# A change to a kernel

A Trainium2 kernel in raw Bass. Each change is traced through the code before it is run; then its result is given, and at the end why.

## The inputs

From the reference program:

~~~python
D_MODEL = 1024
BATCH = 1
SEQ = 512
DEPTH = 2
GRID_W = 64
CTX_LEN = 256
HEAD_DIM = 64
A_HEADS = 8
A_KV_HEADS = 2
B_HEADS = 8
Q_BLOCK = 128
NA_ROWS_MAX = 8
NA_COLS = 16
ROPE_THETA = 10000.0
GLA_HEADS = 4
GLA_DK = D_MODEL // 2
GLA_DV = D_MODEL
GLA_GATE_RANK = 16
GLA_GATE_NORM = 16.0
GLA_CHUNK = 64
N_EXPERTS = 16
EC_CAPACITY = 2
EXPERT_FF = 1024
N_EVEN = (DEPTH + 1) // 2
N_ODD = DEPTH // 2
ATTN_SIZES = (A_HEADS * HEAD_DIM, A_KV_HEADS * HEAD_DIM, A_KV_HEADS * HEAD_DIM, B_HEADS * HEAD_DIM, B_HEADS * HEAD_DIM, B_HEADS * HEAD_DIM)
ATTN_HEADS = (A_HEADS, A_KV_HEADS, A_KV_HEADS, B_HEADS, B_HEADS, B_HEADS)
ATTN_IN = A_HEADS * HEAD_DIM + 2 * A_KV_HEADS * HEAD_DIM + 3 * B_HEADS * HEAD_DIM
ATTN_MIX = (A_HEADS + B_HEADS) * HEAD_DIM
GLA_SIZES = (GLA_DK, GLA_DK, GLA_DV, GLA_DV, GLA_GATE_RANK, GLA_GATE_RANK)
GLA_IN = 2 * GLA_DK + 2 * GLA_DV + 2 * GLA_GATE_RANK
EPS = 1e-6
kernel_name = 'hybrid_gqa_natten_gla_ecmoe_prefix'
~~~

The reference program's inputs, by name, type and shape:

~~~text
x: float32 [1, 512, 1024]
c: float32 [1, 1024]
ctx: float32 [1, 256, 1024]
c_ctx: float32 [1024]
ada_w: float32 [2, 1024, 6144]
ada_b: float32 [2, 6144]
norm1_g: float32 [2, 1024]
norm2_g: float32 [2, 1024]
attn_w_in: float32 [1, 1024, 2304]
attn_w_out: float32 [1, 1024, 1024]
a_q_norm: float32 [1, 64]
a_k_norm: float32 [1, 64]
b_q_norm: float32 [1, 64]
b_k_norm: float32 [1, 64]
na_rpb: float32 [1, 8, 15, 31]
gla_w_in: float32 [1, 1024, 3104]
gla_gk_w_f: float32 [1, 16, 512]
gla_gk_b_f: float32 [1, 512]
gla_gk_w_b: float32 [1, 16, 512]
gla_gk_b_b: float32 [1, 512]
gla_o_norm: float32 [1, 256]
gla_w_out: float32 [1, 1024, 1024]
moe_router: float32 [2, 1024, 16]
moe_w_gate: float32 [2, 16, 1024, 1024]
moe_w_up: float32 [2, 16, 1024, 1024]
moe_w_down: float32 [2, 16, 1024, 1024]
~~~

## The kernel

This version passes the check below. Parts that the changes do not touch are left out, as marked.

~~~python
from collections import namedtuple
from contextlib import ExitStack
import numpy as np
import concourse.bass as bass
from concourse import mybir
F32R = mybir.dt.float32r
WBUF = 3
F32 = mybir.dt.float32
U32 = mybir.dt.uint32
I32 = mybir.dt.int32
ALU = mybir.AluOpType
ACT = mybir.ActivationFunctionType
# ... lines 13 to 15 left out
P = 128
D = 1024
KD = D // P
LAT, CTX = 512, 256
TOK = LAT + CTX
LT, CT = LAT // P, CTX // P
TT = LT + CT
# ... lines 23 to 33 left out
BW = 512
SLOTS = 6
SLOT = 4096
NSH = DR - 1
C_ID, C_ROPE, C_MASKF, C_MASKB, C_RESET = 0, 128, 128 + LT * 128, 256 + LT * 128, 384 + LT * 128
# ... lines 39 to 61 left out
def build(nc, A, out, stop=None):
    ctx = ExitStack()
    with ctx:
        def sb(name, shape, dt=F32):
            return ctx.enter_context(nc.sbuf_tensor(name, shape, dt))
        def sem(name):
            return ctx.enter_context(nc.semaphore(name))
        H = sb("H", [P, TT, D])
        RING = sb("RING", [P, SLOTS, SLOT])
        CONST = sb("CONST", [P, C_ALL])
        VCOL = sb("VCOL", [P, 2, 88])
        SC = sb("SC", [P, KD, 2])
        SCT = sb("SCT", [P, 2, KD, 2])
        MCOL = sb("MCOL", [P, 2, 48, 2])
# ... lines 76 to 83 left out
        STAT = sb("STAT", [P, 320])
        PS = ctx.enter_context(nc.psum_tensor("PS", [P, 8 * BW], F32))
        def bank(b, n=1):
            return PS[:, b * BW:(b + n) * BW]
        ident = CONST[:, C_ID:C_ID + P]
# ... lines 89 to 92 left out
        passed = sem("passed")
# ... lines 94 to 101 left out
        place, filled = {}, [0] * SLOTS
# ... lines 103 to 105 left out
        slot_full = [sem(f"slot_full{s}") for s in range(SLOTS)]
        slot_free = [sem(f"slot_free{s}") for s in range(SLOTS)]
        consts_loaded, small_loaded = sem("consts_loaded"), sem("small_loaded")
        engine_done = {k: sem(f"phase_done_{k}") for k in ("pe", "dve", "act", "pool")}
        def slot(name, k=KD):
            return RING[:, place[name][0], :].rearrange("p (k n) -> p k n", k=k)
        def wait_full(eng, name):
            s, n = place[name]
            eng.wait_ge(slot_full[s], 16 * (n + 1))
# ... lines 115 to 135 left out
        def free(name):
            return slot_free[place[name][0]]
# ... lines 138 to 141 left out
        def end(eng, me):
            eng.drain().then_inc(engine_done[me], 1)
        h_loaded = sem("h_loaded")
        bias_copied = sem("bias_copied")
        bias_loaded = sem("bias_loaded")
        bias_masked = sem("bias_masked")
        vec_loaded = sem("vec_loaded")
        bias_flipped, bias_evac_dve, bias_evac_act = sem("bias_flipped"), sem("bias_evac_dve"), sem("bias_evac_act")
        out_stored = sem("out_stored")
        dve_step, act_step, pool_step = sem("dve_step"), sem("act_step"), sem("pool_step")
        cond_ready, cond_exp = sem("cond_ready"), sem("cond_exp")
        steps = {"dve": 0, "act": 0, "pool": 0}
        def dve_after(ins):
            steps["dve"] += 1
            ins.then_inc(dve_step, 1)
            nc.vector.wait_ge(dve_step, steps["dve"])
        def act_after(ins):
            steps["act"] += 1
            ins.then_inc(act_step, 1)
            nc.scalar.wait_ge(act_step, steps["act"])
        def pool_after(ins):
            steps["pool"] += 1
            ins.then_inc(pool_step, 1)
            nc.gpsimd.wait_ge(pool_step, steps["pool"])
        def group(tag, *names):
            return named(**{n: sem(f"{n}_{tag}") for n in names})
        def uses(sems, counts):
            sems = sems._asdict()
            out, before = [], {k: 0 for k in sems}
            for c in counts:
# ... lines 172 to 178 stand in the diff
                  stored1=8 * t * w) for t, w in ((TT, 0), (TT, 1), (TT, 0), (LT, 1))])))
        prj = group("prj", "product", "squares", "inverse", "rstd", "v_out", "scaled", "stage",
                    "turned", "evac")
        att = group("att", "scores", "biased", "negmax", "probs", "normal", "turned", "evac_act",
                    "evac_dve", "mixed", "evac_mix")
        outp = uses(group("out", "gate_turned", "gate_act", "product", "added"),
                    [dict(gate_turned=1, gate_act=1, product=t, added=t) for t in (TT, LT)])
        routing = ("logits", "shifted", "exps", "aff", "turned", "packed", "routed", "gate_turned", "gate_act")
        rt = uses(group("route", *routing), [dict.fromkeys(routing, 1)] * 2)
        once = ("silu", "hidden", "h_turned", "routes", "idx_next", "ht_high", "ht_low", "y_act", "y_dve")
        ahead = ("x_turned", "xt_act", "xt_dve", "xt_high", "xt_low")
        moe = uses(group("moe", "zeroed", "gathered", "scattered", "readback0", "readback1", "added", *once, *ahead,
# ... lines 191 to 193 left out
        gp = group("gp", "product", "evac_act", "z_out", "gate_x", "gate_abs", "gate_exp", "gate_ln", "cum", "raw")
        gs = group("gs", "e_pos", "e_neg", "diff", "e_diff", "qdec", "kinv", "kst", "kturned", "kst_out",
                   "s0", "s0_out", "a_done", "a_out", "upd", "state", "o_done", "o_out")
        mg = group("mg", "squares", "inverse", "rstd", "scaled", "turned", "evac")
        block = ctx.enter_context(nc.Block())
        wout_a2 = sem("wout_a2")
        wz_loaded = sem("wz_loaded")
        acc_cleared = [sem(f"moe_sum_cleared{l}") for l in range(2)]
# ... lines 202 to 205 left out
        with ExitStack() as shared:
            UT = shared.enter_context(nc.sbuf_tensor("UT", [P, KD, TOK], F32))
            XR = shared.enter_context(nc.sbuf_tensor("XR", [P, 9984], F32))
        WSPLIT = sb("WSPLIT", [P, WBUF, 2, D], F32R)
        sb("XR_below", [P, 9984 - 4 * KD * NPAD])
        XSPLIT = sb("XSPLIT", [P, 2, KD, NPAD], F32R)
        HSPLIT = sb("HSPLIT", [P, 2, KD, NPAD], F32R)
        def xr(at, *shape):
            n = int(np.prod(shape))
            assert at + n <= 9984
            v = XR[:, at:at + n]
# ... lines 217 to 228 stand in the diff
        def qk(j, n=1):
            return QK_A[:, j:j + n] if j < 5 else QK_B[:, j - 5:j - 5 + n]
        BIAS = RING[:, 0:2, :].rearrange("p s n -> p (s n)")[:, 0:B_H * NSH * GRID_W]
        BIAS_N = B_H * NSH * GRID_W // BW
        PROB = xr(3840, 3, TOK)
        PROBT = xr(3840 + 3 * TOK, 2, TOK)
        SQ = xr(3840, 2, BW)
        STAGE = xr(3840 + 1024, 2, BW)
        ROT = xr(3840 + 2048, BW)
        STAGE2 = xr(3840 + 2560, 2, BW)
# ... lines 239 to 244 left out
        GV = ring012[:, 0:TT * D].rearrange("p (t n) -> p t n", t=TT)
        OG = ring012[:, TT * D:(TT + LT) * D].rearrange("p (t n) -> p t n", t=LT)
        GQ = ring012[:, (TT + LT) * D:].rearrange("p (j n) -> p j n", j=G_H)
        GK = xr(0, G_H, TOK)
        CUM = [xr(3072, G_H, TOK), xr(6144, G_H, TOK)]
        GLN, ZT = MROW[:, 0, 0:TOK], MROW[0:48, 1, 0:TOK]
        GO = UT[:, :, :].rearrange("p k t -> p (k t)")[:, 0:LT * D].rearrange("p (t n) -> p t n", t=LT)
        OT = RING[:, 4, :].rearrange("p (k t) -> p k t", k=KD)
        gates = [(d, j) for d in range(2) for j in range(G_H)]
        def lane(d):
            r = RING[:, 3 + d, :]
            return named(QZ=r[:, 0:1024], TMP=r[:, 1024:1792], KI=r[:, 1792:2304], KS=r[:, 2304:3072],
                         AT=r[:, 3072:3584], S=r[:, 3584:4096].rearrange("p (b e) -> p b e", b=2),
                         DEC=STAT[:, 80 + 8 * d:88 + 8 * d],
# ... lines 259 to 265 left out
        def by_slice(row):
            return row.rearrange("p (x k) -> p k x", k=KD)
        MSR = STAT[:, 0:16]
        PH = STAT[:, 16:64]
        SM = STAT[:, 64:80]
        xhat = xr(0, TT, D)
# ... lines 272 to 278 stand in the diff
                    sp.wait_ge(slot_free[s], n)
                sp.dma_start(slot(name) if dst is None else dst, src).then_inc(slot_full[s], 16)
            def load_ada(l, c):
                load(("ada", l, c), A["ada_w"][l].rearrange("(p k) n -> p k n", p=P)[:, :, c * BW:(c + 1) * BW])
            def after_phase(n):
                for done in engine_done.values():
                    sp.wait_ge(done, n)
            def load_experts(l, ready):
                w3 = [A[w][l].rearrange("e (p k) n -> p e k n", p=P)
                      for w in ("moe_w_gate", "moe_w_up", "moe_w_down")]
                def half_matrix(s, e):
                    return w3[s // 2][:, bass.ds(e, 1) if not isinstance(e, int) else slice(e, e + 1),
                                      4 * (s % 2):4 * (s % 2) + 4, :].rearrange("p e k n -> p (e k) n")
                for s, wait in ready:
                    wait()
                    sp.wait_ge(slot_free[s], place[("moe", l, 0, s)][1])
                    sp.dma_start(RING[:, s, :].rearrange("p (k n) -> p k n", k=4), half_matrix(s, 0)).then_inc(slot_full[s], 16)
                def refill(slots, e):
                    for s in slots:
                        sp.wait_ge(slot_free[s], e + place[("moe", l, 0, s)][1])
                        sp.dma_start(RING[:, s, :].rearrange("p (k n) -> p k n", k=4), half_matrix(s, e)
                                     ).then_inc(slot_full[s], 16)
                refill(range(4), 1)
                with sp.Fori(2, E) as e:
                    refill(range(4), e)
                    refill(range(4, 6), e - 1)
                refill(range(4, 6), E - 1)
            def load_win(c):
                lo, hi = c * BW, min((c + 1) * BW, ATTN_IN)
                load(("win", c), A["attn_w_in"][0].rearrange("(p k) n -> p k n", p=P)[:, :, lo:hi],
# ... lines 309 to 314 stand in the diff
            for c in (0, 1):
                load_win(c)
            for i, c in enumerate(range(4, 12)):
                load_ada(0, c)
                if i in (1, 3, 5):
                    load_win(2 + i // 2)
            load_ada(1, 0)
            after_phase(3)
            sp.wait_ge(bias_copied, 48)
            for half in range(2):
                for h in range(B_H):
                    src = bass.AP(RPB.tensor, 96 + h * DR * DC + (1 - half) * DC + NA_COLS - GRID_W,
# ... lines 327 to 333 stand in the diff
            for a, arrived in enumerate((slot_full[place[("wout", 0, 0)][0]], wout_a2)):
# ... lines 335 to 341 stand in the diff
            load_experts(0, [(s, {0: lambda: sp.wait_ge(att.biased, B_H * LT),
                                  3: lambda: after_phase(4)}.get(s, lambda: None)) for s in (0, 1, 3, 4, 2, 5)])
            w = A["gla_w_in"][0].rearrange("(p k) n -> p k n", p=P)
            for c in range(6):
                load(("gla", c), w[:, :, c * BW:(c + 1) * BW])
            after_phase(11)
            for h in range(2):
                load(("wout", 1, h), A["gla_w_out"][0][h * 512:(h + 1) * 512, :].rearrange("(k p) n -> p k n", p=P),
                     slot(("wout", 1, h), 4))
            load_experts(1, [(s, {0: lambda: after_phase(12),
                                  4: lambda: after_phase(13)}.get(s, lambda: None)) for s in (0, 1, 2, 5, 3, 4)])
            after_phase(15)
            sp.dma_start(out.rearrange("(t p) d -> p t d", p=P), H[:, 0:LT, :]).then_inc(out_stored, 16)
            sp.wait_ge(out_stored, 16)
        @block.tensor
# ... lines 357 to 379 stand in the diff
                def logits(t):
                    pe.wait_ge(s.evac_act, s.n.evac_act + t + 1)
                    pe.wait_ge(s.evac_dve, s.n.evac_dve + t + 1)
                    for k in range(KD):
                        last = mm(bank(4)[:, t * E:(t + 1) * E], UT[:, k, t * P:(t + 1) * P], RW[:, l, k, :],
                                  start=(k == 0), stop=(k == KD - 1))
                    if t == tiles - 1:
                        last.then_inc(rt[l].logits, 1)
                for t in range(tiles):
# ... lines 389 to 392 left out
                    for k in range(KD):
                        last = nc.tensor.transpose(bank(2 * (t % 2) + k // 4)[:, (k % 4) * P:(k % 4 + 1) * P],
                                                   xhat[:, t, k::KD], ident)
                    last.then_inc(s.turned, 1)
# ... lines 397 to 400 left out
            def gate_rows(s, l, vec, b0):
                for w in range(2):
                    for k in range(KD):
                        last = mm(bank(b0 + 2 * w + k // 4)[:, (k % 4) * P:(k % 4 + 1) * P],
                                  MCOL[:, l, vec * KD + k, w:w + 1].to_broadcast([P, P]), ident, start=True, stop=True)
                last.then_inc(s.gate_turned, 1)
            def out_projection(l, tiles, MIXT):
# ... lines 408 to 413 left out
                for t in range(tiles):
# ... lines 415 to 421 left out
                    last.then_inc(s.product, 1)
                pe.drain().then_inc(free(("wout", l, 0)), 1)
                pe.drain().then_inc(free(("wout", l, 1)), 1)
            def route(l, tiles):
# ... lines 426 to 430 left out
                last.then_inc(s.turned, 1)
# ... lines 432 to 438 left out
            def experts(l):
# ... lines 440 to 446 left out
                def product(e, i, sl, k, first, out, X):
                    if k == 3:
                        pe.wait_ge(slot_free[sl], place[("moe", l, 0, sl)][1] + 1 + (e if sl < 4 else e - 1))
                    else:
                        pe.wait_ge(s.low, s.n.low + parts_done(e, i))
                    w, kk = WSPLIT[:, buffer_of(e, i)], (sl % 2) * 4 + k
# ... lines 453 to 457 left out
                def step(e):
                    first, final = isinstance(e, int) and e == 0, isinstance(e, int) and e == E
                    for i, sl, k, _ in slices(e):
# ... lines 461 to 473 left out
                        product(e, i, sl, k, first, (0, 2, 4)[sl // 2], XSPLIT if sl < 4 else HSPLIT)
# ... lines 475 to 481 left out
                turn_rows(XG, s.x_turned)
                pe.wait_ge(s.padded, s.n.padded + 1)
                step(0)
                step(1)
                with pe.Fori(2, E) as e:
                    step(e)
                step(E)
# ... lines 489 to 495 stand in the diff
            norm_turn(0, 0, TT)
            end(pe, "pe")
            begin(pe, "pe", 2)
            units = [(c, t) for c in range(5) for t in range(TT)]
            def turn_heads(u):
                c, t = units[u]
# ... lines 502 to 507 left out
                for cols in ((0, 1, 2, 3), (0, 2, 3), (0, 1, 2, 3), (0, 1))[c]:
                    last = nc.tensor.transpose(bank(4 + u % 2)[:, cols * P:(cols + 1) * P],
                                               src[:, cols * P:(cols + 1) * P], ident)
                last.then_inc(prj.turned, 1)
            for u, (c, t) in enumerate(units):
                w = min(BW, ATTN_IN - c * BW)
# ... lines 514 to 518 left out
                for k in range(KD):
                    last = mm(bank(u % 4)[:, 0:w], UT[:, k, t * P:(t + 1) * P], slot(("win", c))[:, k, 0:w],
                              start=(k == 0), stop=(k == KD - 1))
                last.then_inc(prj.product, 1)
                if t == TT - 1:
                    pe.drain().then_inc(free(("win", c)), 1)
# ... lines 525 to 529 left out
            def attend(first, N):
                for i in range(first, N + 3):
                    if i < N:
# ... lines 533 to 540 left out
                        mm(bank(b0 + 1)[:, 0:CTX], q, key[:, LAT:TOK], start=True, stop=True).then_inc(att.scores, 1)
                        ada((3, i))
                    j = i - 2
                    if first <= j < N:
# ... lines 545 to 552 left out
                        last.then_inc(att.turned, 1)
# ... lines 554 to 600 left out
            for c in range(2):
                wait_full(pe, ("gla", c))
                for j in range(G_H):
                    for lo, hi in ((0, LAT), (LAT, TOK))[:1 + c]:
# ... lines 605 to 608 left out
                        last.then_inc(gp.product, 1)
                pe.drain().then_inc(free(("gla", c)), 1)
            for lo, hi in ((0, LAT), (LAT, TOK)):
# ... lines 612 to 614 left out
                last.then_inc(gp.product, 1)
            for c in range(2, 6):
                wait_full(pe, ("gla", c))
                for t in range(TT if c < 4 else LT):
# ... lines 619 to 622 left out
                    last.then_inc(gp.product, 1)
                pe.drain().then_inc(free(("gla", c)), 1)
# ... lines 625 to 636 left out
            for h in range(G_H):
# ... lines 638 to 667 left out
                for i in range(2 * LT):
                    for d in range(2):
# ... lines 670 to 684 left out
                        if i < 2 * LT - 1:
                            half = slice(eo * CHUNK, (eo + 1) * CHUNK)
                            mm(bank(b0 + 2)[:, 256:512], L.KS[half, t * P:(t + 1) * P],
# ... lines 688 to 690 left out
            for t in range(LT):
# ... lines 692 to 694 left out
                for k in range(KD):
                    last = nc.tensor.transpose(bank(2 * (t % 2) + k // 4)[:, (k % 4) * P:(k % 4 + 1) * P],
                                               GO[:, t, k * P:(k + 1) * P], ident)
                last.then_inc(mg.turned, 1)
# ... lines 699 to 703 left out
            norm_turn(1, 1, LT)
            route(1, LT)
            end(pe, "pe")
            begin(pe, "pe", 14)
            experts(1)
            end(pe, "pe")
        @block.vector
# ... lines 711 to 721 stand in the diff
                            dve.wait_ge(ada_s.cols, 6 * l + i + 1)
                            at = 48 + KD * (i // 3)
                            v.scalar_tensor_tensor(out=ACOL[:, l, i // 3], in0=MCOL[:, l, i * KD:(i + 1) * KD, :], scalar=1.0,
                                                   in1=VCOL[:, l, at:at + KD].unsqueeze(2).to_broadcast([P, KD, 2]),
                                                   op0=ALU.add, op1=ALU.mult)
            def norm(l, w, tiles):
                s = norm_s[(l, w)]
                dve.wait_ge(s.sumsq, s.n.sumsq + tiles)
                dve_after(v.tensor_scalar(MSR[:, 0:tiles], STAT[:, 304:304 + tiles], 1.0 / D, EPS, ALU.mult, ALU.add))
                v.reciprocal(STAT[:, 8:8 + tiles], MSR[:, 0:tiles]).then_inc(s.inverse, 1)
                dve.wait_ge(s.rstd, s.n.rstd + 1)
                for t in range(tiles + 1):
                    if t < tiles:
                        v.tensor_scalar(xhat[:, t, :], H[:, t, :], MSR[:, t:t + 1], None, ALU.mult).then_inc(s.xhat, 1)
                    if t:
                        u = t - 1
                        dve.wait_ge(s.turned, s.n.turned + u + 1)
                        st = 0 if u < LT else 1
                        for k in range(4, KD):
                            last = v.tensor_scalar(UT[:, k, u * P:(u + 1) * P],
                                                   bank(2 * (u % 2) + 1)[:, (k - 4) * P:(k - 3) * P],
                                                   ACOL[:, l, w, k, st:st + 1], MCOL[:, l, 3 * w * KD + k, st:st + 1],
                                                   ALU.mult, ALU.add)
                        last.then_inc(s.evac_dve, 1)
            def residual(l, tiles):
# ... lines 747 to 751 left out
                for t in range(tiles):
                    dve.wait_ge(s.product, s.n.product + t + 1)
# ... lines 754 to 756 left out
                    v.engine_nop().then_inc(s.added, 1)
            def route(l, tiles):
# ... lines 759 to 776 left out
                v.engine_nop().then_inc(s.aff, 1)
                dve.wait_ge(s.turned, s.n.turned + 1)
# ... lines 779 to 792 left out
                v.engine_nop().then_inc(s.packed, 1)
# ... lines 794 to 798 left out
            def experts(l):
# ... lines 800 to 803 left out
                v.engine_nop().then_inc(s.zeroed, 1)
# ... lines 805 to 809 left out
                v.engine_nop().then_inc(s.padded, 1)
# ... lines 811 to 825 left out
                def weigh(e):
                    dve.wait_ge(s.routes, s.n.routes + e + 1)
                    dve.wait_ge(s.used, s.n.used + first_slice(e + 2))
                    v.tensor_scalar(Y[0:n, BW:D], bank(5)[0:n], GCUR[0:n, :], None, ALU.mult).then_inc(s.y_dve, 1)
                def step(e):
# ... lines 831 to 835 left out
                    for i, sl, k, _ in slices(e):
# ... lines 837 to 849 left out
                        if i == (GU - 1 if first else GU + 2):
                            dve.wait_ge(s.silu, s.n.silu + e + 1)
                            dve.wait_ge(s.used, s.n.used + first_slice(e) + GU)
                            v.tensor_tensor(HID[0:n], SIL[0:n], bank(2, 2)[0:n], ALU.mult).then_inc(s.hidden, 1)
# ... lines 854 to 859 left out
                weigh(E - 1)
                buf = xr(0, 2, D)
                dve.wait_ge(rt[l].gate_act, rt[l].n.gate_act + 1)
                for t in range(TT if l == 0 else LT):
                    dve.wait_ge((s.readback0, s.readback1)[t % 2], s.n.readback0 + 16 * (t // 2 + 1))
                    b = buf[:, t % 2, :]
# ... lines 866 to 871 stand in the diff
            v.tensor_tensor(SC[:, :, :], SCT[:, 0], cv, ALU.mult).then_inc(cond_ready, 1)
            dve.wait_ge(consts_loaded, ACT_CONSTS)
# ... lines 874 to 880 stand in the diff
            norm(0, 0, TT)
            end(dve, "dve")
            begin(dve, "dve", 2)
            for u, (c, t) in enumerate([(c, t) for c in range(5) for t in range(TT)]):
                if c == 4:
                    dve.wait_ge(prj.product, u + 1)
                    v.engine_nop().then_inc(prj.scaled, 1)
                    ada((2, u))
# ... lines 889 to 892 left out
                dve_after(v.tensor_reduce(ph[:, 0:8], SQ[:, u % 2, :].rearrange("p (h d) -> p h d", d=HD), X_AXIS, ALU.add))
                dve_after(v.tensor_scalar(ph[:, 8:16], ph[:, 0:8], 1.0 / HD, EPS, ALU.mult, ALU.add))
                v.reciprocal(ph[:, 16:24], ph[:, 8:16]).then_inc(prj.inverse, 1)
                dve.wait_ge(prj.rstd, u + 1)
                if u >= 2:
                    dve.wait_ge(prj.turned, u - 1)
                st = STAGE[:, u % 2, :]
                last = v.tensor_tensor(st.rearrange("p (h d) -> p h d", d=HD), ps.rearrange("p (h d) -> p h d", d=HD),
                                       ph[:, 0:8].unsqueeze(2).to_broadcast([P, 8, HD]), ALU.mult)
# ... lines 902 to 935 left out
                v.engine_nop().then_inc(prj.stage, 1)
# ... lines 937 to 939 left out
            def softmax(first, N):
                nbias = 0
                for i in range(first, N + 3):
                    if i < N:
# ... lines 944 to 947 left out
                        if u.biased:
                            nbias += 1
                            lo = (u.head * NSH + (ROWS - 2 - 2 * u.t)) * GRID_W
                            v.tensor_tensor(bank(b0), bank(b0), BIAS[:, lo:lo + LAT], ALU.add).then_inc(att.biased, 1)
# ... lines 952 to 958 left out
                    if first <= j < N:
# ... lines 960 to 963 left out
                        v.tensor_scalar(pr, pr, SM[:, 9:10], None, ALU.mult).then_inc(att.normal, 1)
# ... lines 965 to 968 left out
                    if first <= j < N:
                        dve.wait_ge(att.turned, j + 1)
# ... lines 971 to 974 left out
            for i in range(0, BIAS_N, 2):
                dve.wait_ge(bias_flipped, i + 1)
                v.tensor_copy(BIAS[:, i * BW:(i + 1) * BW], bank(i % 4)).then_inc(bias_evac_dve, 1)
# ... lines 978 to 998 left out
            for i, (d, j) in enumerate(gates):
                dve.wait_ge(gp.gate_abs, i + 1)
                bcol = VCOL[:, 1, 80 + 4 * d + j:81 + 4 * d + j]
                v.tensor_scalar(GTMP, bank(4 + 2 * (i % 2), 2)[:, 0:TOK], bcol, 0.0, ALU.add, ALU.min).then_inc(gp.gate_x, 1)
# ... lines 1003 to 1012 left out
                v.engine_nop().then_inc(gp.cum, 1)
# ... lines 1014 to 1018 left out
            for h in range(G_H):
                for d in range(2):
# ... lines 1021 to 1035 left out
                    v.engine_nop().then_inc(gs.qdec, 1)
# ... lines 1037 to 1043 left out
                    v.tensor_tensor(L.KI, L.KI, GK[:, h, 0:LAT], ALU.mult).then_inc(gs.kinv, 1)
                    dve.wait_ge(gs.e_diff, n + 1)
                    v.tensor_tensor(L.KS, L.TMP, GK[:, h, :], ALU.mult).then_inc(gs.kst, 1)
                for d in range(2):
# ... lines 1048 to 1056 left out
                    v.engine_nop().then_inc(gs.a_out, 1)
                for i in range(2 * LT):
                    for d in range(2):
                        L = lanes[d]
                        if i < 2 * LT - 1:
# ... lines 1062 to 1067 left out
                            v.scalar_tensor_tensor(out=L.S[:, (i + 1) % 2, :], in0=L.S[:, i % 2, :],
                                                   scalar=L.DEC[:, c:c + 1], in1=bank(4 * d + 2)[:, 256:512],
                                                   op0=ALU.mult, op1=ALU.add).then_inc(gs.state, 1)
                        if i % 2:
# ... lines 1072 to 1079 left out
                            else:
                                dve.wait_ge(gs.o_out, k - 1)
                                v.tensor_tensor(o, o, ob, ALU.add).then_inc(gs.o_out, 1)
            end(dve, "dve")
            begin(dve, "dve", 11)
            st = STAT[:, 0:48]
            dve.wait_ge(mg.squares, LT * G_H)
            dve_after(v.tensor_scalar(st[:, 16:32], st[:, 0:16], 1.0 / G_DV, EPS, ALU.mult, ALU.add))
            v.reciprocal(st[:, 32:48], st[:, 16:32]).then_inc(mg.inverse, 1)
            dve.wait_ge(mg.rstd, 1)
            for t in range(LT):
                o = GO[:, t, :].rearrange("p (h e) -> p h e", h=G_H)
                dve_after(v.tensor_tensor(o, o, st[:, 4 * t:4 * t + 4].unsqueeze(2).to_broadcast([P, G_H, G_DV]), ALU.mult))
                dve_after(v.tensor_tensor(o, o, ONORM[:, :].unsqueeze(1).to_broadcast([P, G_H, G_DV]), ALU.mult))
                v.tensor_tensor(GO[:, t, :], GO[:, t, :], OG[:, t, :], ALU.mult).then_inc(mg.scaled, 1)
# ... lines 1095 to 1098 left out
            begin(dve, "dve", 13)
            norm(1, 1, LT)
            route(1, LT)
            end(dve, "dve")
            begin(dve, "dve", 14)
            experts(1)
            end(dve, "dve")
# ... lines 1106 to 1118 stand in the diff
                    act_after(a(sq_junk, H[:, t, :], ACT.Square, accum_out=STAT[:, 304 + t:305 + t]))
                    act.drain().then_inc(norm_s[(l, w)].sumsq, 1)
            def norm(l, w, tiles):
                s = norm_s[(l, w)]
                act.wait_ge(s.inverse, s.n.inverse + 1)
                a(MSR[:, 0:tiles], STAT[:, 8:8 + tiles], ACT.Sqrt).then_inc(s.rstd, 1)
                for u in range(tiles):
                    act.wait_ge(s.turned, s.n.turned + u + 1)
                    st = 0 if u < LT else 1
                    for k in range(4):
                        last = a(UT[:, k, u * P:(u + 1) * P], bank(2 * (u % 2))[:, k * P:(k + 1) * P], ACT.Identity,
                                 bias=MCOL[:, l, 3 * w * KD + k, st:st + 1], scale=ACOL[:, l, w, k, st:st + 1])
                    last.then_inc(s.evac_act, 1)
            def experts(l):
                s, n = moe[l], NSLOT[l]
                XT, SIL, Y = xr(1024, KD, NPAD), xr(3584, D), xr(4608, D)
                def modulate(e):
                    act.wait_ge(s.x_turned, s.n.x_turned + e + 1)
                    for k in range(4):
                        b = bank(6)[:, k * P:k * P + n]
                        for st, lo, hi in ((0, 0, CAP_L), (1, CAP_L, n))[:1 if n == CAP_L else 2]:
                            last = a(XT[:, k, lo:hi], b[:, lo:hi], ACT.Identity, bias=MCOL[:, l, 3 * KD + k, st:st + 1],
                                     scale=ACOL[:, l, 1, k, st:st + 1])
                    last.then_inc(s.xt_act, 1)
                def higher_rows(e):
                    act.wait_ge(s.xt_act, s.n.xt_act + e + 1)
                    act.wait_ge(s.xt_dve, s.n.xt_dve + e + 1)
                    a(XSPLIT[:, 0], XT, ACT.Copy).then_inc(s.xt_high, 1)
# ... lines 1147 to 1150 left out
                def weigh(e):
                    act.wait_ge(s.routes, s.n.routes + e + 1)
                    act.wait_ge(s.used, s.n.used + first_slice(e + 2))
                    a(Y[0:n, 0:BW], bank(4)[0:n], ACT.Copy, scale=GCUR[0:n, :]).then_inc(s.y_act, 1)
                def step(e):
# ... lines 1156 to 1160 left out
                    for i, sl, k, owner in slices(e):
                        if k == 0:
                            act.wait_ge(slot_full[sl], (owner + place[("moe", l, 0, sl)][1] + 1) * 16)
                        if not first or i >= WBUF:
                            act.wait_ge(s.used, s.n.used + first_slice(e) + i + 1 - WBUF)
                        a(WSPLIT[:, buffer_of(e, i), 0], RING[:, sl, k * D:(k + 1) * D], ACT.Copy).then_inc(s.high, 1)
# ... lines 1167 to 1191 left out
            def vectors(eng, l, what):
                for at, src in what:
                    n = int(np.prod(src.shape)) // D
                    eng.dma_start(VCOL[:, l, at:at + KD * n].rearrange("p (v k) -> p v k", k=KD),
                                  src.rearrange("(v p k) -> p v k", p=P, k=KD)).then_inc(
                                      vec_loaded if at >= 64 else consts_loaded, 16)
            vectors(act, 0, ((64, A["c"][0]), (72, A["c_ctx"])))
            act.dma_start(CONST[:, :], A["shape_constants"]).then_inc(consts_loaded, 16)
# ... lines 1200 to 1212 stand in the diff
            end(act, "act")
            begin(act, "act", 2)
            act_units = [(c, t) for c in range(5) for t in range(TT)]
            def evac_heads(u):
                c, t = act_units[u]
                if c == 4:
                    return
                act.wait_ge(prj.turned, u + 1)
                b = bank(4 + u % 2)
                tok = slice(t * P, (t + 1) * P)
                for i, (col, num, dst, gain) in enumerate((
                        ((0, 4, 0, None),), ((0, 1, 4, None), (2, 2, 5, 0)), ((0, 2, 7, 0), (2, 2, 9, 1)), ((0, 2, 11, 1),))[c]):
                    src = b[:, col * P:(col + num) * P].rearrange("p (j x) -> p j x", x=P)
                    if gain is None:
                        last = a(qk(dst, num)[:, :, tok], src, ACT.Copy)
                    else:
                        last = a(qk(dst, num)[:, :, tok], src, ACT.Copy, scale=GB[:, gain:gain + 1])
                last.then_inc(prj.evac, 1)
            for u, (c, t) in enumerate(act_units):
                b = bank(u % 4)
                act.wait_ge(prj.product, u + 1)
                if c < 4:
                    if u >= 2:
                        act.wait_ge(prj.scaled, u - 1)
                    a(SQ[:, u % 2, :], b, ACT.Square).then_inc(prj.squares, 1)
                if c == 1:
                    a(V[:, t, 0:P], b[:, P:2 * P], ACT.Copy).then_inc(prj.v_out, 1)
                elif c == 3:
                    a(V[:, t, P:P + 256], b[:, 256:512], ACT.Copy).then_inc(prj.v_out, 1)
                elif c == 4:
                    a(V[:, t, P + 256:P + 512], b[:, 0:256], ACT.Copy).then_inc(prj.v_out, 1)
                else:
                    act.drain().then_inc(prj.v_out, 1)
                if c < 4:
                    act.wait_ge(prj.inverse, u + 1)
                    ph = PH[:, 24 * (u % 2):24 * (u % 2) + 24]
# ... lines 1249 to 1255 stand in the diff
                for i in range(first, N + 3):
                    if i < N:
                        u = heads[i]
                        lo = 0 if u.t < LT else LAT
                        act.wait_ge(att.negmax, i + 1)
                        if i >= 3:
# ... lines 1262 to 1268 stand in the diff
                        if j >= 2:
                            act.wait_ge(att.mixed, j - 1)
                        if heads[j].t < LT:
                            a(PROBT[:, j % 2, 0:LAT], bank(4), ACT.Copy).then_inc(att.evac_act, 1)
                        else:
                            act.drain().then_inc(att.evac_act, 1)
                    j = i - 3
                    if first <= j < N:
                        u = heads[j]
                        act.wait_ge(att.mixed, j + 1)
                        a(UT[u.base:u.base + HD, u.mix, u.t * P:(u.t + 1) * P], bank(6)[u.base:u.base + HD, 0:P],
                          ACT.Copy).then_inc(att.evac_mix, 1)
            exponentials(0, N_A)
            for i in range(1, BIAS_N, 2):
                act.wait_ge(bias_flipped, i + 1)
                a(BIAS[:, i * BW:(i + 1) * BW], bank(i % 4), ACT.Copy).then_inc(bias_evac_act, 1)
# ... lines 1285 to 1288 left out
            a(by_slice(MROW[:, 0, :]), bank(4, 2).rearrange("p (k x) -> p k x", k=KD), ACT.Copy).then_inc(outp[0].gate_act, 1)
            squares(0, 1, TT, outp[0])
            end(act, "act")
            def route(l, tiles):
# ... lines 1293 to 1299 left out
                act.drain().then_inc(s.gate_act, 1)
# ... lines 1301 to 1315 left out
            def out_bank():
                act.wait_ge(gp.product, n_out + 1)
                return bank(n_out % 4)
            for c in range(2):
                for j in range(G_H):
                    if c == 0:
                        a(GQ[:, j, :], out_bank(), ACT.Copy, scale=G_DK ** -0.5).then_inc(gp.evac_act, 1)
                        n_out += 1
                    else:
                        for lo, hi in ((0, LAT), (LAT, TOK)):
                            a(GK[:, j, lo:hi], out_bank()[:, 0:hi - lo], ACT.Copy).then_inc(gp.evac_act, 1)
                            n_out += 1
            for lo, hi in ((0, LAT), (LAT, TOK)):
                a(ZT[:, lo:hi], out_bank()[0:48, 0:hi - lo], ACT.Copy).then_inc(gp.evac_act, 1)
                n_out += 1
            for c in range(2, 4):
                for t in range(TT):
                    a(GV[:, t, (c - 2) * BW:(c - 1) * BW], out_bank(), ACT.Copy).then_inc(gp.evac_act, 1)
                    n_out += 1
            for c in range(4, 6):
                for t in range(LT):
                    a(OG[:, t, (c - 4) * BW:(c - 3) * BW], out_bank(), ACT.Silu).then_inc(gp.evac_act, 1)
# ... lines 1338 to 1350 left out
            for h in range(G_H):
# ... lines 1352 to 1362 left out
                for d in range(2):
                    L = lanes[d]
                    act.wait_ge(gs.kturned, 2 * h + d + 1)
                    a(L.KS, bank(4 * d, 2)[:, 0:TOK], ACT.Copy).then_inc(gs.kst_out, 1)
            end(act, "act")
            begin(act, "act", 11)
            for t in range(LT):
                for h in range(G_H):
                    a(xr(9216, G_DV), GO[:, t, h * G_DV:(h + 1) * G_DV], ACT.Square,
                      accum_out=STAT[:, 4 * t + h:4 * t + h + 1]).then_inc(mg.squares, 1)
                    act.wait_ge(mg.squares, 4 * t + h + 1)
            act.wait_ge(mg.inverse, 1)
            a(STAT[:, 0:16], STAT[:, 32:48], ACT.Sqrt).then_inc(mg.rstd, 1)
            for t in range(LT):
                act.wait_ge(mg.turned, t + 1)
# ... lines 1378 to 1384 left out
            a(by_slice(MROW[:, 0, :]), bank(4, 2).rearrange("p (k x) -> p k x", k=KD), ACT.Copy).then_inc(outp[1].gate_act, 1)
# ... lines 1386 to 1395 left out
        def _(pool):
            g = nc.gpsimd
            for i, g_ in enumerate(("a_q_norm", "a_k_norm")):
                pool.dma_start(GA[:, i, :], A[g_][0:1, :].to_broadcast([P, HD])).then_inc(small_loaded, 16)
            for i, g_ in enumerate(("b_q_norm", "b_k_norm")):
                for half in range(2):
                    pool.dma_start(GB[half * HD:(half + 1) * HD, i:i + 1],
                                   A[g_].rearrange("a d -> d a")).then_inc(small_loaded, 16)
            for l in range(2):
                pool.dma_start(RW[:, l], A["moe_router"][l].rearrange("(p k) e -> p k e", p=P)).then_inc(small_loaded, 16)
# ... lines 1406 to 1409 left out
            for at, src in ((80, A["gla_gk_b_f"]), (84, A["gla_gk_b_b"])):
                pool.dma_start(VCOL[:, 1, at:at + 4], src[0].rearrange("(j p) -> p j", p=P), allow_slow_non_contiguous=True).then_inc(small_loaded, 16)
            pool.dma_start(ONORM[:, :], A["gla_o_norm"][0:1, :].to_broadcast([P, G_DV])).then_inc(small_loaded, 16)
            pool.dma_start(GKW[0:16, :], A["gla_gk_w_f"][0]).then_inc(small_loaded, 16)
            pool.dma_start(GKW[32:48, :], A["gla_gk_w_b"][0]).then_inc(small_loaded, 16)
# ... lines 1415 to 1426 left out
            def experts(l):
# ... lines 1428 to 1438 left out
                def scatter(e):
# ... lines 1440 to 1446 left out
                    pool.indirect_dma_start(ACC[l], bass.IndirectOffsetOnAxis(IDXS[0:n, 0:1], 0), Y[0:n, :], None,
                                            compute_op=ALU.add).then_inc(s.scattered, 16)
# ... lines 1449 to 1491 left out
            pool.drain().then_inc(bias_masked, 1)
# ... lines 1493 to 1532 left out
~~~

## The check

Each version is built for the chip and then run in the instruction-level simulator with its race detector on. The run must end, and the outputs must be finite and agree with the reference within bounds. A version can fail by a data race, a semaphore race, a deadlock, NaN or inf, wrong values, a read of memory that it has not written, or a refusal by the build. The simulator fills memory that was never written with NaN and refuses most reads of bytes that still belong to an earlier tile.

## Change 1, to the kernel above

~~~diff
--- before.py
+++ after.py
@@ -172,7 +172,7 @@
                 out.append(named(**sems, n=named(**before)))
                 before = {k: before[k] + c[k] for k in before}
             return out
-        ada_s = group("ada", "product", "rows", "turned", "cols")
+        ada_s = group("ada", "summed", "turned", "cols")
         norm_s = dict(zip(((0, 0), (0, 1), (1, 0), (1, 1)), uses(
             group("norm", "sumsq", "inverse", "rstd", "xhat", "turned", "evac_act", "evac_dve", "stored0", "stored1"),
             [dict(sumsq=t, inverse=1, rstd=1, xhat=t, turned=t, evac_act=t, evac_dve=t, stored0=8 * t * w,
@@ -217,12 +217,29 @@
             return v if len(shape) == 1 else v.rearrange(
                 "p (a b) -> p a b" if len(shape) == 2 else "p (a b c) -> p a b c",
                 **dict(zip("abc", shape)))
-        def ada_steps(l, vectors):
-            return [x for v in vectors for x in (("chunk", l, 2 * v), ("chunk", l, 2 * v + 1), ("turn", l, v))]
-        ada_at = {(0, i): [x] for i, x in enumerate(ada_steps(0, (0, 1)))}
-        ada_at |= {(2, 2 * i + 1): [x] for i, x in enumerate(ada_steps(0, (2, 3, 4, 5)))}
-        ada_at |= {(3, 5 * i + 3): [x] for i, x in enumerate(ada_steps(1, range(6)))}
-        ADA_ROWS = XR[0:2, 7800:8824]
+        ada_at = {}
+        def ada_streams(l, vec):
+            return 2 if l == 0 or vec < 2 else 1
+        def ada_place(place, *steps):
+            ada_at.setdefault(place, []).extend(steps)
+        def ada_chunk(phase, at, l, c, counts, turn_after, cols_after):
+            k = 0
+            for i, n in enumerate(counts):
+                ada_place((phase, at + i), *(("slice", l, c, kk) for kk in range(k, k + n)))
+                k += n
+            if c % 2:
+                ada_place((phase, at + len(counts) - 1 + turn_after), ("turn", l, c // 2))
+                ada_place((phase, at + len(counts) - 1 + cols_after), ("cols", l, c // 2))
+        for c in range(4):
+            ada_chunk(0, c, 0, c, (KD,), 0, 1)
+        for c in range(4, 12):
+            ada_chunk(2, (c - 4) * 18 // 5, 0, c, (3, 3, 2), 0, 1)
+        for c in range(4):
+            ada_chunk(3, 12 * c, 1, c, (1,) * KD, 1, 2)
+        for c in range(4, 12):
+            ada_chunk(3, 48 + (c - 4) * 11 // 2, 1, c, (2, 2, 2, 2), 1, 2)
+        ADA_SUM = xr(7800, 2, D)
+        ONE = STAT[:, 312:313]
         V = xr(0, TT, (A_KV + B_H) * HD)
         QK_A = RING[:, 2, 0:5 * TOK].rearrange("p (j t) -> p j t", j=5)
         QK_B = RING[:, 3:5, :].rearrange("p s n -> p (s n)")[:, 0:8 * TOK].rearrange("p (j t) -> p j t", j=8)
@@ -272,7 +289,6 @@
         sq_junk = xr(6144, D)
         @block.sync
         def _(sp):
-            sp.dma_start(H[:, 0:LT, :], A["x"][0].rearrange("(t p) d -> p t d", p=P)).then_inc(h_loaded, 16)
             def load(name, src, dst=None):
                 s, n = place[name]
                 if n:
@@ -309,6 +325,7 @@
                      slot(("win", c))[:, :, 0:hi - lo])
             for c in range(2):
                 load_ada(0, c)
+            sp.dma_start(H[:, 0:LT, :], A["x"][0].rearrange("(t p) d -> p t d", p=P)).then_inc(h_loaded, 16)
             sp.dma_start(H[:, LT:TT, :], A["ctx"][0].rearrange("(t p) d -> p t d", p=P)).then_inc(h_loaded, 16)
             for c in range(2, 4):
                 load_ada(0, c)
@@ -327,7 +344,7 @@
                                   [[1, GRID_W], [DC, NSH], [1, GRID_W]])
                     sp.dma_start(BIAS[half * GRID_W:(half + 1) * GRID_W, h * NSH * GRID_W:(h + 1) * NSH * GRID_W]
                                  .rearrange("p (s c) -> p s c", s=NSH), src).then_inc(bias_loaded, 16)
-            for c in range(1, 9):
+            for c in range(1, 5):
                 load_ada(1, c)
             sp.wait_ge(att.scores, N_A)
             dst = RING[:, place[("wout", 0, 0)][0], :].rearrange("p (k n) -> p k n", k=4)
@@ -335,7 +352,7 @@
                 sp.dma_start(dst[a * HD:(a + 1) * HD],
                              A["attn_w_out"][0][a * 256:(a + 1) * 256, :].rearrange("(j p) n -> p j n", p=HD)
                              ).then_inc(arrived, 16)
-            for c in range(9, 12):
+            for c in range(5, 12):
                 load_ada(1, c)
             load(("wout", 0, 1), A["attn_w_out"][0][512:1024, :].rearrange("(k p) n -> p k n", p=P),
                  slot(("wout", 0, 1), 4))
@@ -357,23 +374,16 @@
         def _(pe):
             mm = nc.tensor.matmul
             def ada(where):
-                for what, l, i in ada_at.get(where, ()):
-                    if what == "chunk":
-                        g = 12 * l + i
-                        wait_full(pe, ("ada", l, i))
-                        if g:
-                            pe.wait_ge(ada_s.rows, g)
-                        if g % 2 == 0 and g:
-                            pe.wait_ge(ada_s.cols, g // 2)
-                        for k in range(KD):
-                            last = mm(bank(7)[0:2, :], SC[:, k, :], slot(("ada", l, i))[:, k, :],
-                                      start=(k == 0), stop=(k == KD - 1))
-                        last.then_inc(ada_s.product, 1)
-                        pe.drain().then_inc(free(("ada", l, i)), 1)
-                    else:
-                        pe.wait_ge(ada_s.rows, 12 * l + 2 * i + 2)
-                        for k in range(KD):
-                            last = nc.tensor.transpose(bank(7)[:, 2 * k:2 * k + 2], ADA_ROWS[:, k::KD], ident[0:2, 0:2])
+                for what, l, vec, *_ in ada_at.get(where, ()):
+                    if what == "turn":
+                        pe.wait_ge(ada_s.summed, 6 * l + vec + 1)
+                        if (l, vec) != (0, 0):
+                            pe.wait_ge(ada_s.cols, 6 * l + vec)
+                        ns = ada_streams(l, vec)
+                        for st in range(ns):
+                            for k in range(KD):
+                                last = mm(bank(7)[:, ns * k + st:ns * k + st + 1], ADA_SUM[:, st, k::KD], ONE,
+                                          start=True, stop=True)
                         last.then_inc(ada_s.turned, 1)
             def norm_turn(l, w, tiles):
                 s = norm_s[(l, w)]
@@ -489,7 +499,7 @@
             pe.wait_ge(consts_loaded, ACT_CONSTS)
             pe.wait_ge(small_loaded, POOL_CONSTS)
             pe.wait_ge(cond_ready, 1)
-            for i in range(6):
+            for i in range(5):
                 ada((0, i))
             end(pe, "pe")
             begin(pe, "pe", 1)
@@ -711,11 +721,31 @@
         def _(dve):
             v = nc.vector
             def ada(where):
-                for what, l, i in ada_at.get(where, ()):
-                    if what == "turn":
+                for what, l, i, *k in ada_at.get(where, ()):
+                    if what == "slice":
+                        k, cols = k[0], slice((i % 2) * BW, (i % 2 + 1) * BW)
+                        if k == 0:
+                            wait_full(dve, ("ada", l, i))
+                            if i % 2 == 0 and (l, i) != (0, 0):
+                                dve.wait_ge(ada_s.turned, 6 * l + i // 2)
+                        w = slot(("ada", l, i))[:, k, :]
+                        for st in range(ada_streams(l, i // 2)):
+                            total = ADA_SUM[:, st, cols]
+                            if k == 0:
+                                last = v.tensor_scalar(total, w, SC[:, k, st:st + 1], None, ALU.mult)
+                            else:
+                                last = v.scalar_tensor_tensor(out=total, in0=w, scalar=SC[:, k, st:st + 1], in1=total,
+                                                              op0=ALU.mult, op1=ALU.add)
+                            dve_after(last)
+                        if k == KD - 1:
+                            v.engine_nop().then_inc(free(("ada", l, i)), 1)
+                            if i % 2:
+                                v.engine_nop().then_inc(ada_s.summed, 1)
+                    if what == "cols":
                         dve.wait_ge(ada_s.turned, 6 * l + i + 1)
-                        v.tensor_tensor(MCOL[:, l, i * KD:(i + 1) * KD, :],
-                                        bank(7)[:, 0:16].rearrange("p (k w) -> p k w", w=2),
+                        columns = bank(7)[:, 0:16].rearrange("p (k w) -> p k w", w=2) if ada_streams(l, i) == 2 \
+                            else bank(7)[:, 0:KD].unsqueeze(2).to_broadcast([P, KD, 2])
+                        v.tensor_tensor(MCOL[:, l, i * KD:(i + 1) * KD, :], columns,
                                         VCOL[:, l, i * KD:(i + 1) * KD].unsqueeze(2).to_broadcast([P, KD, 2]),
                                         ALU.add).then_inc(ada_s.cols, 1)
                         if i in (1, 4):
@@ -866,6 +896,7 @@
                     dve_after(v.tensor_tensor(b, b, MROW[:, 0 if t < LT else 1, :], ALU.mult))
                     v.tensor_tensor(H[:, t, :], H[:, t, :], b, ALU.add).then_inc(s.added, 1)
             dve.wait_ge(cond_exp, 1)
+            dve_after(v.memset(ONE, 1.0))
             cv = VCOL[:, 0, 64:80].rearrange("p (w k) -> p k w", w=2)
             dve_after(v.tensor_scalar(SCT[:, 1], SCT[:, 0], 1.0, None, ALU.add))
             dve_after(v.reciprocal(SCT[:, 0], SCT[:, 1]))
@@ -874,7 +905,7 @@
             dve.wait_ge(small_loaded, POOL_CONSTS)
             v.tensor_scalar(GA[:, 0, :], GA[:, 0, :], HD ** -0.5, None, ALU.mult)
             v.tensor_scalar(GB[:, 0:1], GB[:, 0:1], HD ** -0.5, None, ALU.mult)
-            for i in range(6):
+            for i in range(5):
                 ada((0, i))
             end(dve, "dve")
             begin(dve, "dve", 1)
@@ -1106,13 +1137,6 @@
         @block.scalar
         def _(act):
             a = nc.scalar.activation
-            def ada(where):
-                for what, l, i in ada_at.get(where, ()):
-                    if what == "chunk":
-                        act.wait_ge(ada_s.product, 12 * l + i + 1)
-                        if i % 2 == 0 and (l, i) != (0, 0):
-                            act.wait_ge(ada_s.turned, 6 * l + i // 2)
-                        a(ADA_ROWS[:, (i % 2) * BW:(i % 2 + 1) * BW], bank(7)[0:2, :], ACT.Copy).then_inc(ada_s.rows, 1)
             def squares(l, w, tiles, updated):
                 for t in range(tiles):
                     act.wait_ge(updated.added, updated.n.added + t + 1)
@@ -1200,13 +1224,10 @@
             vectors(act, 0, ((48, A["norm1_g"][0]), (0, A["ada_b"][0]), (56, A["norm2_g"][0])))
             act.wait_ge(vec_loaded, 32)
             a(SCT[:, 0], VCOL[:, 0, 64:80].rearrange("p (w k) -> p k w", w=2), ACT.Exp, scale=-1.0).then_inc(cond_exp, 1)
-            for i in range(6):
-                ada((0, i))
-                if i == 3:
-                    act.wait_ge(h_loaded, 32)
-                    for t in range(TT):
-                        act_after(a(sq_junk, H[:, t, :], ACT.Square, accum_out=STAT[:, 304 + t:305 + t]))
-                        act.drain().then_inc(norm_s[(0, 0)].sumsq, 1)
+            act.wait_ge(h_loaded, 32)
+            for t in range(TT):
+                act_after(a(sq_junk, H[:, t, :], ACT.Square, accum_out=STAT[:, 304 + t:305 + t]))
+                act.drain().then_inc(norm_s[(0, 0)].sumsq, 1)
             end(act, "act")
             begin(act, "act", 1)
             norm(0, 0, TT)
@@ -1249,7 +1270,6 @@
                     a(ph[:, 0:8], ph[:, 16:24], ACT.Sqrt).then_inc(prj.rstd, 1)
                 if u:
                     evac_heads(u - 1)
-                ada((2, u))
             end(act, "act")
             begin(act, "act", 3)
             def exponentials(first, N):
@@ -1262,7 +1282,6 @@
                             act.wait_ge(att.turned, i - 2)
                         a(PROB[:, i % 3, lo:TOK], bank(2 * (i % 2), 2)[:, lo:TOK], ACT.Exp, bias=SM[:, 3 + i % 3:4 + i % 3],
                           accum_out=SM[:, 6 + i % 3:7 + i % 3]).then_inc(att.probs, 1)
-                        ada((3, i))
                     j = i - 2
                     if first <= j < N:
                         act.wait_ge(att.turned, j + 1)
~~~

### Trace

1. Hunks in the diff's order.
 - `ada_s` loses `product` and `rows`, and gains `summed`.
 - The schedule now has "slice", "turn" and "cols" steps. `ADA_SUM = xr(7800, 2, D)` and `ONE = STAT[:, 312:313]` are new.
 - SP moves the load of `H[:, 0:LT]` after ada chunks 0 and 1. Layer-1 loads are split 1..4 and 5..11 around `att.scores`.
 - PE drops the chunk matmuls. It keeps a "turn" of matmuls of `ADA_SUM` by `ONE` into bank 7. Its phase-0 loop has 5 trips.
 - DVE gains the slice sums (reads of `SC` and the ring slot, writes of `ADA_SUM`), the slot frees, `summed`, the "cols" step, the memset of `ONE`, and 5 trips.
 - ACT loses all ada steps. The phase-0 squares run straight after `h_loaded`.

2. Space and overlap of `ADA_SUM`. 7800 + 2048 = 9848 ≤ 9984. `xhat` ends at 6144, `sq_junk` at 7168, `PROBT` at 3840 + 2304 + 1536 = 7680, and `STAGE2` at 6400 + 1024 = 7424. None reaches 7800. Lines 239 to 244 are left out and settle nothing here. `XSPLIT` and `HSPLIT` alias the end of XR, but they belong to the experts, after phase 3.

3. `ONE` is column 312 of 320. The squares write 304..309, so they do not touch it. Its memset goes through `dve_after` and precedes the `SC` write that increments `cond_ready`. PE runs `pe.wait_ge(cond_ready, 1)` before any turn, so PE's reads of `ONE` are ordered.

4. Arithmetic. Slice k computes w[p,k,n] * SC[p,k,st] and adds it over k per partition. The turn gives out[m] = sum over p of ADA_SUM[p, st, 8m+k], at column ns*k+st. With ns = 2 that is the (k, w) layout of `bank(7)[:, 0:16]`. The old transposes took `ADA_ROWS[:, k::KD]`, the same column mapping. Each matmul is complete alone with `start=True`, so clearing the bank's bits harms no sum, because nothing accumulates. For layer 1, vectors 2..5, ns = 1 and the eight columns are broadcast to both streams. Later printed layer-1 uses such as `norm(1, 1, LT)` and `route(1, LT)` take only latent tiles. Operands are SBUF [128,128] with step 8 and [128,1], output in PSUM: legal.

5. Phase-0 schedule. Place 0: slices of chunk 0. Place 1: slices of chunk 1, then turn 0. Place 2: cols 0, then chunk 2. Place 3: chunk 3, then turn 1. Place 4: cols 1. Five trips cover it. PE's turn 0 waits `summed` 1; turn 1 waits `summed` 2 and `cols` 1, which DVE reaches in place 2. Chunk 2's first slice waits `turned` 1, closing the overwrite of `ADA_SUM`. No cycle.

6. Phase-2 schedule. Starts are 0, 3, 7, 10, 14, 18, 21, 25 for chunks 4..11, each with three trips. Chunk 11 ends at 27, cols at 28, and there are 30 units. SP loads win 2 after chunk 5, win 3 after chunk 7 and win 4 after chunk 9. Even with one ada slot, chunk 5 needs chunk 4 freed at 2, chunk 7 needs chunk 6 at 9, and chunk 9 needs chunk 8 at 16. The windows are needed at 12, 18 and 24. That closes.

7. Phase-3 schedule. Chunk c < 4 starts at 12c: 0, 12, 24, 36, and chunk 3 ends at 43. Chunks 4..11 start at 48, 53, 59, 64, 70, 75, 81, 86, and the last cols is at 91. Does the move of the `att.scores` wait deadlock? If N_A is 8 heads × 6 tiles = 48, loading chunk 4 needs at worst chunk 3 freed at 43, before score 48. Chunk 5 needs chunk 4 freed at 51 and is loaded after the wait, whose 48 scores do not depend on it. The turn falls one place after the last slice, so PE waits for DVE work of an earlier unit. The slot assignment itself is left out. On the printed lines there is no cycle.

8. Slice chain. Each slice op goes through `dve_after`, so `in1=total` at k sees k-1. The slot is freed by `v.engine_nop().then_inc(...)` after the last awaited op, and `summed` likewise. PE's reads of `ADA_SUM` follow `summed`. These orders hold.

9. Who orders DVE's new read of `SC`? The writer is `v.tensor_tensor(SC[:, :, :], SCT[:, 0], cv, ALU.mult).then_inc(cond_ready, 1)`, not wrapped in `dve_after`. Before the change only PE's matmuls read `SC`, behind `pe.wait_ge(cond_ready, 1)`. Now the first slice on DVE reads `SC[:, k, st:st + 1]` as a pointer scalar with k = 0, st = 0.

10. Everything DVE executes between those two is printed: `wait_ge(consts_loaded, ACT_CONSTS)`, `wait_ge(small_loaded, POOL_CONSTS)`, the `GA` and `GB` scalings without any increment, and `wait_full(dve, ("ada", 0, 0))`. Line 873 is the first of these and line 874 opens the next hunk, so no unseen line stands between. The turned wait is skipped for (0, 0).

11. Can one of those waits carry the order indirectly? `consts_loaded` is incremented by DMAs that ACT issues without waiting on `cond_ready`. `small_loaded` comes from pool DMAs of weights; some of pool's lines are left out, but the printed ones wait on nothing of DVE. `slot_full` for chunk 0 comes from SP's first load, which waits on no `cond_ready`. `dve_step` was last awaited at the second reciprocal step, before the `SC` write. The next awaited count belongs to the first slice itself, after it has read `SC`.

12. Do the two scalings between them close it? The Trainium skill's Vector engine page says DRAIN does not make a same-engine read-after-write safe, names a [P,1] statistic used as a scalar operand as the stale case, and reports that one intervening DVE op removed it in measurement. Silicon would thus probably give right numbers. That observation is not a semaphore order. The kernel treats its own engine's writes as needing a wait: `dve_after` between each dependent pair, `dve.wait_ge(gs.o_out, k - 1)` for an older write by DVE, and `dve.wait_ge(ada_s.cols, 6 * l + i + 1)` after its own `MCOL` write. The `SC` read has no such wait.

13. Remaining places. "cols" reads bank 7 after `turned`, and PE rewrites bank 7 only after `cols`. ACT's squares wait `h_loaded` 32, which both H loads supply, so moving one is harmless. ACT's removed waits on `turned` and `product` have no remaining printed users.

14. Weighing. The arithmetic, schedules and slot frees close on the printed lines. The open one is `SC`: written by DVE, read by DVE a few instructions later, with `cond_ready` awaited only on PE. It occurs at the first slice on every schedule, before any output exists. The forecast is a data race on `SC`; the remaining doubt is whether the detector accepts the two intervening Vector ops as order.

Verdict before the run: it fails with a data race (chance of passing: 23 in 100).

### Result

The version failed with a data race.

~~~text
RaceCondition: Single-core race (core 0)
READ(SC) without proper synchronization with prior op WRITE(SC) which is DVE instruction #4, but this READ is only synchronized with DVE instructions through #3.
Prior Instruction I-5401 : DVE TensorTensor wait:S[dve_step]>=3 out=[dt.float32@SC_set:[[16, 128], [1, 16]]] in=[dt.float32@SCT_set:[[32, 128], [1, 16]], dt.float32@VCOL_set+64:[[176, 128], [1, 8], [8, 2]]] op=AluOpType.mult  update:S[cond_ready]++1
Current Instruction I-5407 : DVE TensorScalarPtr wait:S[slot_full0]>=16 out=[dt.float32@XR_set+7800:[[9984, 128], [1, 512]]] in=[dt.float32@RING_set:[[24576, 128], [1, 512]], dt.float32@SC_set:[[16, 128], [1, 1]]] op0=AluOpType.mult reverse0=False op1=AluOpType.bypass reverse1=False apply_transpose=False is_tensor_scalar_addr=False is_scalar_tensor_tensor=False is_tensor_tensor_scan=False negate_second_output=False  update:S[dve_step]++1
~~~

## Trying a fix

Step 9 found this: I-5401 is the `SC` write, DVE instruction #4, which raises `cond_ready`; I-5407 is chunk 0's first slice, writing `XR_set+7800`. DVE is synchronized only through #3, the last `dve_step` wait. DVE must await `cond_ready` itself, once, before any slice.

~~~diff
--- before.py
+++ after.py
@@ -902,4 +902,5 @@
             dve_after(v.reciprocal(SCT[:, 0], SCT[:, 1]))
             v.tensor_tensor(SC[:, :, :], SCT[:, 0], cv, ALU.mult).then_inc(cond_ready, 1)
+            dve.wait_ge(cond_ready, 1)
             dve.wait_ge(consts_loaded, ACT_CONSTS)
             dve.wait_ge(small_loaded, POOL_CONSTS)
~~~

The added wait stands behind the write that raises `cond_ready` to 1, so it can always be met and covers every later DVE read of `SC`. PE's wait and all counts stay as they were, and no space is added. The race stopped the run early, so a second fault could still show: in the left-out users of XR above 7800, or in the slot order of phases 2 and 3. The printed schedules close, so a pass is likelier. Chance of passing: 79 in 100.

The patched version passed the check.

The pass confirms that the missing wait on the `SC` write was the fault, and that the left-out lines hide none that the check finds; the patched version was not run on a chip. The patch cures the fault for the check. "DVE must await `cond_ready` itself" is too strong: wrapping the write in `dve_after`, with its `cond_ready` increment and PE's wait on that dropped, would order it as well.

## Why change 1 failed

The rule behind the message: a DVE read of SBUF needs a wait or an explicit drain that covers the earlier DVE write, and program order does not count as one. Before the change the printed readers of `SC` were PE matmuls, protected by `pe.wait_ge(cond_ready, 1)`.

For a chip, the Trainium skill's Vector engine page calls consecutive same-engine read-after-write unsafe, yet measured that one intervening DVE op removes it. Two stand here, so this case is likely harmless; not run.

On a chip. Only the checker objects to this; by the code and the pages no harm to the result on a chip follows (not run).

The trace in hindsight. Steps 9 to 11 decided it: no wait between the write of `SC` and its read carries the order.

Step 11 is false in "`dve_step` was last awaited at the second reciprocal step": one reciprocal stands there, and it is the third awaited step, value 3. The conclusion stands.

Step 11 also rested on pool lines left out, and step 7 on a guessed N_A of 48 and an unseen slot assignment. The race message bears out step 11; the patched version's pass shows that step 7's schedule does not deadlock in the simulator.

The result settles step 14's doubt: the detector does not accept two intervening Vector ops as order.

To carry over. When a change moves the read of a buffer to the engine that wrote it, check that this engine itself awaits the write, or something ordered after the write's completion; an increment awaited only by the former reader does not order it for the race detector, even with other Vector ops between.
